# A change to a kernel

A Trainium2 kernel in Tile. Each change is traced through the code before it is run; then its result is given, and at the end why.

## The inputs

From the reference program:

~~~python
D_MODEL = 1024
BATCH = 1
SEQ = 1024
DEPTH = 2
DEC_BATCH = 8
DEC_SEQ = 16
PAST_LEN = 256
CHUNK = 64
HEAD_DIM = 64
N_HEADS_A = 8
BAND_CHUNKS = 8
BAND_PAST = BAND_CHUNKS * CHUNK
MAX_REL = 128
N_HEADS_B = 4
WIDTH_A = N_HEADS_A * HEAD_DIM
WIDTH_B = N_HEADS_B * 2 * HEAD_DIM
ATTN_IN = 3 * WIDTH_A + 3 * WIDTH_B
ATTN_OUT = WIDTH_A + WIDTH_B
CONV_WIDTH = 3
D_FF = -(-8 * D_MODEL // (3 * 256)) * 256
ROPE_THETA = 10000.0
EPS = 1e-6
Q_BLOCK = 128
NEG = -1e30
N_ATTN_LAYERS = (DEPTH + 1) // 2
N_CONV_LAYERS = DEPTH // 2
kernel_name = "chunk_stream_hybrid_band_diff_conv"
_drawn_inputs = setup_inputs
def setup_inputs(seed: int = 0) -> dict:
    key = jax.random.key(seed)
    ks = jax.random.split(key, 32)
    f = jnp.float32
    a_past = min(BAND_PAST, PAST_LEN)
    nrm = lambda k, shape, scale: jax.random.normal(k, shape, f) * scale
    return {
        'x_prompt': nrm(ks[0], (BATCH, SEQ, D_MODEL), 1.0),
        'x_sample': nrm(ks[1], (DEC_BATCH, DEC_SEQ, D_MODEL), 1.0),
        'cache_a_k': nrm(ks[2], (N_ATTN_LAYERS, DEC_BATCH, a_past, N_HEADS_A, HEAD_DIM), 1.0),
        'cache_a_v': nrm(ks[3], (N_ATTN_LAYERS, DEC_BATCH, a_past, N_HEADS_A, HEAD_DIM), 1.0),
        'cache_b_k': nrm(ks[4], (N_ATTN_LAYERS, DEC_BATCH, PAST_LEN, N_HEADS_B, 2, HEAD_DIM), 1.0),
        'cache_b_v': nrm(ks[5], (N_ATTN_LAYERS, DEC_BATCH, PAST_LEN, N_HEADS_B, 2 * HEAD_DIM), 1.0),
        'state_conv': nrm(ks[6], (N_CONV_LAYERS, DEC_BATCH, CONV_WIDTH - 1, D_MODEL), 1.0),
        'norm_mix': 1.0 + nrm(ks[7], (DEPTH, D_MODEL), 0.02),
        'norm_ffn': 1.0 + nrm(ks[8], (DEPTH, D_MODEL), 0.02),
        'norm_final': 1.0 + nrm(ks[9], (D_MODEL,), 0.02),
        'w_attn_in': nrm(ks[10], (N_ATTN_LAYERS, D_MODEL, ATTN_IN), D_MODEL ** -0.5),
        'w_attn_out': nrm(ks[11], (N_ATTN_LAYERS, ATTN_OUT, D_MODEL), ATTN_OUT ** -0.5),
        'rel_bias': nrm(ks[12], (N_ATTN_LAYERS, N_HEADS_A, 2 * MAX_REL + 1), 0.1),
        'lambda_q1': nrm(ks[13], (N_ATTN_LAYERS, HEAD_DIM), 0.1),
        'lambda_k1': nrm(ks[14], (N_ATTN_LAYERS, HEAD_DIM), 0.1),
        'lambda_q2': nrm(ks[15], (N_ATTN_LAYERS, HEAD_DIM), 0.1),
        'lambda_k2': nrm(ks[16], (N_ATTN_LAYERS, HEAD_DIM), 0.1),
        'subln_g': 1.0 + nrm(ks[17], (N_ATTN_LAYERS, 2 * HEAD_DIM), 0.02),
        'w_conv_in': nrm(ks[18], (N_CONV_LAYERS, D_MODEL, 3 * D_MODEL), D_MODEL ** -0.5),
        'conv_w': nrm(ks[19], (N_CONV_LAYERS, CONV_WIDTH, D_MODEL), CONV_WIDTH ** -0.5),
        'w_conv_out': nrm(ks[20], (N_CONV_LAYERS, D_MODEL, D_MODEL), D_MODEL ** -0.5),
        'w_ffn_gate': nrm(ks[21], (DEPTH, D_MODEL, D_FF), D_MODEL ** -0.5),
        'w_ffn_up': nrm(ks[22], (DEPTH, D_MODEL, D_FF), D_MODEL ** -0.5),
        'w_ffn_down': nrm(ks[23], (DEPTH, D_FF, D_MODEL), D_FF ** -0.5),
    }
def setup_inputs(seed=0):
    import zlib
    import numpy as np
    out = dict(_drawn_inputs(seed))
    spreads = {}
    factors = {'norm_ffn': 2.728, 'norm_final': 2.846, 'rel_bias': 7.019, 'subln_g': 3.652}
    for name, (base, spread) in spreads.items():
        noise = np.random.default_rng([zlib.crc32(name.encode()), seed]).standard_normal(out[name].shape)
        drawn = base * np.exp(spread * noise) if base else spread * noise
        out[name] = __import__('jax').numpy.asarray(drawn.astype(out[name].dtype))
    for name, factor in factors.items():
        out[name] = (out[name] * factor).astype(out[name].dtype)
    return out
~~~

## The kernel

This version passes the check below. Parts that the changes do not touch are left out, as marked.

~~~python
import heapq
import math
from contextlib import ExitStack
import numpy as np
import concourse.bass as bass
import concourse.tile as tile
from concourse import mybir
from concourse.masks import make_identity
F32 = mybir.dt.float32
F32R = mybir.dt.float32r
I32 = mybir.dt.int32
AF = mybir.ActivationFunctionType
ALU = mybir.AluOpType
DRAM = bass.MemoryType.DRAM
PSUM = bass.MemoryType.PSUM
P = 128
D = 1024
SEQ = 1024
DB, DS = 8, 16
NS = DB * DS
T = SEQ + NS
NB = 3
BLK = T // NB
KT = D // P
FF = 2816
FT = FF // P
PAST = 256
HD = 64
NHA, NHB = 8, 4
EPS = 1e-6
NEG = -1e30
LAM_INIT = 0.8 - 0.6 * math.exp(-0.0)
NY = 8
CHUNK = 4
PACE = 4.25
LAG = 8
TURN = 6
RBUFS = {"st": 6, "k": 2, "q": 2, "v": 4, "pT": 2, "ot": 2, "kc": 1, "vc": 1, "se": 3, "os": 2, "ks": 1, "qbd": 2, "vn": 1,
         "smask": 1, "bmask": 1, "rb": 3}
GBUFS = ({"bias": 2, "sb": 1, "e": 9}, {"tab": 2, "e": 5})
class Loom:
    def __init__(self):
        self.now, self.n, self.heap = 0, 0, []
    def spawn(self, gen, wait=0):
        self.n += 1
        heapq.heappush(self.heap, (self.now + wait, self.n, gen))
    def step(self):
        self.now += 1
        while self.heap and self.heap[0][0] <= self.now:
            at, n, gen = heapq.heappop(self.heap)
            wait = next(gen, None)
            if wait is not None:
                heapq.heappush(self.heap, (at + wait, n, gen))
    def drain(self):
        while self.heap:
            self.step()
class Banks:
    def __init__(self, tc, name, bufs):
        self.tc, self.name, self.bufs = tc, name, bufs
    def __enter__(self):
        self.stack = ExitStack().__enter__()
        self.pools = {t: self.stack.enter_context(self.tc.tile_pool(name=f"{self.name}{t}", bufs=n, space=PSUM, reuse_waits="tile")) for t, n in self.bufs.items()}
        return self
    def __exit__(self, *a):
        return self.stack.__exit__(*a)
    def tile(self, shape, dt, tag, name):
        return self.pools[tag].tile(shape, dt, tag=tag, name=name)
class K:
    def __init__(self, ctx, tc, i, o):
        self.tc, self.nc, self.i, self.o = tc, tc.nc, i, o
        self.ctx = ctx
        pool = lambda name, bufs, **kw: ctx.enter_context(tc.tile_pool(name=name, bufs=bufs, **kw))
        self.cp = pool("const", 1)
        self.tp = pool("tmp", 2)
        self.dp = pool("scratch", 1, space=DRAM)
        self.n = 0
        self.late = []
    def slot(self, name, shape=(P, T), dt=F32):
        self.n += 1
        return self.yp.tile(list(shape), dt, tag="y", name=f"{name}_{self.n}", bufs=NY)
    def tmp(self, name, shape, dt=F32, bufs=2):
        self.n += 1
        return self.tp.tile(list(shape), dt, tag=name, name=f"{name}_{self.n}", bufs=bufs)
    def get(self, tag, name, shape, dt=F32):
        self.n += 1
        pool, bufs = (self.rp, RBUFS[tag]) if tag in RBUFS else (self.gp, self.gbufs[tag])
        return pool.tile(list(shape), dt, tag=tag, name=f"{name}_{self.n}", bufs=bufs)
    def stage(self, name, dt=F32):
        return self.get("rb" if name == "rb" else "st", name, (P, BLK), dt)
    def early(self, name, dt=F32):
        return self.get({"sq": "ot", "ssq": "se", "diag": "pT", "rb": "rb"}[name], name, (P, BLK), dt)
    def small(self, name, dt=F32):
        self.n += 1
        return self.bp.tile([P, BLK], dt, tag=name, name=f"{name}_{self.n}", bufs=4 if name == "rb" else 2)
    def psum(self, pp, tag, shape=(P, BLK)):
        self.n += 1
        return pp.tile(list(shape), F32, tag=tag, name=f"ps_{tag}_{self.n}")
    def consts(self):
        nc, i, cp = self.nc, self.i, self.cp
        self.ident = cp.tile([P, P], F32, name="ident")
        make_identity(nc, self.ident)
        self.ones = cp.tile([P, P], F32, name="ones")
        nc.vector.memset(self.ones, 1.0)
        self.onesr = cp.tile([P, P], F32R, name="onesr")
        nc.vector.tensor_copy(self.onesr, self.ones)
        self.g = cp.tile([P, 5, KT], F32, name="gains")
        nc.sync.dma_start(self.g, i["gains"])
    def weights(self, src):
        nc = self.nc
        self.n += 1
        n = self.n
        raw = self.wp.tile([P, 8, P], F32, tag="wr", name=f"wr_{n}", bufs=2)
        nc.sync.dma_start(raw, src)
        hi = self.wp.tile([P, 8, P], F32R, tag="wh", name=f"wh_{n}", bufs=self.wbufs)
        lo = self.wp.tile([P, 8, P], F32R, tag="wl", name=f"wl_{n}", bufs=self.wbufs)
        nc.scalar.copy(hi, raw)
        nc.vector.tensor_tensor(lo, raw, hi.bitcast(F32), ALU.subtract)
        return hi, lo
    def mm3(self, ps, pairs, step=None):
        nc = self.nc
        n = len(pairs)
        for j, (wh, wl, xh, xl) in enumerate(pairs):
            nc.tensor.matmul(ps, wh, xh, start=(j == 0), stop=False)
            nc.tensor.matmul(ps, wh, xl, start=False, stop=False)
            nc.tensor.matmul(ps, wl, xh, start=False, stop=(j == n - 1))
            if step is not None:
                step()
        for late in self.late:
            late[0] -= 1
        due = [late for late in self.late if late[0] <= 0]
        self.late = [late for late in self.late if late[0] > 0]
        for late in due:
            late[1]()
    def product(self, ps, w, h, c, step=None):
        self.mm3(ps, [(w[0][:, k, :], w[1][:, k, :], h[k][0][:, c], h[k][1][:, c]) for k in range(KT)], step)
    def begin_norm(self, gi, htile, pp, tag, tmp=None, early=False):
        return {"gi": gi, "h": [None] * KT, "rb": [None] * NB, "acc": [None] * NB, "new": htile, "pp": pp, "tag": tag, "tmp": tmp or self.small, "early": early}
    def norm_tile(self, st, m, b, xb):
        nc = self.nc
        c = slice(b * BLK, (b + 1) * BLK)
        if st["new"] is not None:
            if st["h"][m] is None:
                st["h"][m] = (st["new"]("hh"), st["new"]("hl"))
            hi, lo = st["h"][m]
            gs = self.g[:, st["gi"], m:m + 1]
            if st["early"] and m % 2:
                nc.gpsimd.tensor_scalar(hi[:, c], xb, gs, 1.0, ALU.mult, ALU.mult)
            else:
                nc.scalar.activation(hi[:, c], xb, AF.Copy, scale=gs)
            nc.vector.scalar_tensor_tensor(lo[:, c], xb, gs, hi[:, c].bitcast(F32), ALU.mult, ALU.subtract)
        if not st["early"]:
            self.norm_sum(st, m, b, xb)
    def norm_sum(self, st, m, b, xb):
        nc = self.nc
        tp = st["tmp"]
        sq = tp("sq")
        nc.scalar.activation(sq, xb, AF.Square)
        if st["acc"][b] is None:
            st["acc"][b] = sq
        else:
            acc = tp("ssq")
            eng = nc.vector if (st["early"] and m % 3) or (st["new"] is None and m % 2) else nc.gpsimd
            eng.tensor_tensor(acc, st["acc"][b], sq, ALU.add)
            st["acc"][b] = acc
        if m == KT - 1:
            if st["early"]:
                self.norm_end(st, b)()
            elif b < NB - 1:
                self.late.append([3, lambda: self.late.append([5, self.norm_end(st, b)])])
            elif st["new"] is not None:
                self.late.append([1, lambda: self.late.append([2, self.norm_end(st, b)])])
            else:
                while self.late:
                    self.late.pop(0)[1]()
                self.norm_end(st, b)()
    def norm_end(self, st, b):
        tp = st["tmp"]
        ps = self.sums(st["pp"], st["tag"], st["acc"][b])
        r = self.rstd(ps[:, :3], D, *[self.tmp(t, (P, 3)) for t in "vty"])
        dg = self.diagonals(r, tp)
        def rest():
            q = self.spread(st["pp"], st["tag"], dg)
            rb = st["rb"][b] = tp("rb")
            self.nc.scalar.copy(rb, q)
            if "then" in st:
                st["then"](b, q, rb)
        return rest
    def sums(self, pp, tag, sq):
        ps = self.psum(pp, tag)
        for j in range(3):
            self.nc.tensor.matmul(ps[:, j:j + 1], sq[:, j * P:(j + 1) * P], self.ones[:, 0:1], start=True, stop=True)
        return ps
    def rstd(self, sums, width, v, t, y):
        ve = self.nc.vector
        ve.tensor_scalar(v, sums, 1.0 / width, EPS, ALU.mult, ALU.add)
        ve.tensor_scalar(t.bitcast(I32), v.bitcast(I32), 1, None, ALU.logical_shift_right)
        ve.tensor_scalar(y.bitcast(I32), t.bitcast(I32), -1.0, float(0x5F3759DF), ALU.mult, ALU.add)
        for _ in range(3):
            ve.scalar_tensor_tensor(t, y, -0.5, y, ALU.mult, ALU.mult)
            ve.tensor_tensor(t, t, v, ALU.mult)
            ve.scalar_tensor_tensor(y, t, 1.5, y, ALU.add, ALU.mult)
        return y
    def diagonals(self, r, tp):
# ... lines 204 to 208 left out
        for p in range(2):
            dg = tp("diag", F32R)
            for j in range(3):
                c, by = slice(j * P, (j + 1) * P), parts[:, p, j:j + 1].bitcast(F32)
                if p == 0:
                    nc.scalar.activation(dg[:, c], self.ident, AF.Copy, scale=by)
                else:
                    nc.gpsimd.tensor_scalar(dg[:, c], self.ident, by, 1.0, ALU.mult, ALU.mult)
            out.append(dg)
        return out
    def spread(self, pp, tag, dg):
        ps = self.psum(pp, tag)
        for p in range(2):
            self.nc.tensor.matmul(ps, self.onesr, dg[p], start=(p == 0), stop=(p == 1))
        return ps
    def accumulate(self, pp, x, y, wsrc, last=None, step=None, banks="g"):
        nc = self.nc
        nk = len(y)
        per = 8 // nk
        cut = [slice(b * BLK, (b + 1) * BLK) for b in range(NB)]
        def one(w, m, b):
            mm = m % per
            ps = self.psum(pp, banks[(m * NB + b) % len(banks)], (P, 512))[:, :BLK]
            self.mm3(ps, [(w[0][:, mm * nk + k, :], w[1][:, mm * nk + k, :], y[k][0][:, cut[b]], y[k][1][:, cut[b]]) for k in range(nk)], step)
            nc.vector.tensor_tensor(x[m][:, cut[b]], ps, x[m][:, cut[b]], ALU.add)
        if last is None:
            for mg in range(KT // per):
                w = self.weights(wsrc[mg])
                for m in range(mg * per, (mg + 1) * per):
                    for b in range(NB):
                        one(w, m, b)
        else:
            w = [self.weights(wsrc[mg]) for mg in range(KT // per)]
            for b in range(NB):
                for m in range(KT):
                    one(w[m // per], m, b)
                    last(m, b)
    def split(self, src):
        nc = self.nc
        hi = self.slot("sh", dt=F32R)
        lo = self.slot("sl", dt=F32R)
        nc.scalar.copy(hi, src)
        nc.vector.tensor_tensor(lo, src, hi.bitcast(F32), ALU.subtract)
        return hi, lo
    def lam(self):
        nc, i, cp = self.nc, self.i, self.cp
        lt = self.get("st", "lamin", (P, 4, HD))
        src = i["lam"]
        nc.sync.dma_start(lt, bass.AP(src.tensor, src.offset, [[0, P], [HD, 4], [1, HD]]))
        sm = cp.tile([P, 2], F32, name="lamsm")
        for j in range(2):
# ... lines 260 to 262 left out
        lam = cp.tile([P, 1], F32, name="lam")
# ... lines 264 to 266 left out
        pm = cp.tile([P, 2], F32, name="pm")
        nc.sync.dma_start(pm, i["parity"])
        lc = cp.tile([P, 1], F32, name="lamc")
        nc.vector.tensor_scalar(lc, pm[:, 1:2], lam, pm[:, 0:1], ALU.mult, ALU.add)
        self.lamc = lc
        sg = cp.tile([P, 1], F32, name="sublg")
        nc.sync.dma_start(sg, i["subln"])
        gs = cp.tile([P, 1], F32, name="subls")
        nc.vector.tensor_scalar(gs, sg, 1.0 - LAM_INIT, None, ALU.mult)
        self.gsub = gs
    def tables(self, rb):
        nc, i = self.nc, self.i
        t = [self.get("tab", nm, (P, T)) for nm in ("cos", "sin")]
        self.rot = []
        for b in range(NB):
            c = slice(b * BLK, (b + 1) * BLK)
            for z, nm in zip(t, ("cos", "sin")):
                nc.sync.dma_start(z[:, c], i[nm][:, c])
            nc.vector.tensor_tensor(t[0][:, c], t[0][:, c], rb[b], ALU.mult)
            nc.gpsimd.tensor_tensor(t[1][:, c], t[1][:, c], rb[b], ALU.mult)
            self.rot.append((t[0][:, c], t[1][:, c]))
    def project(self, pp, st, g, ft, loom, order, w, banks=""):
        nc, i = self.nc, self.i
        h = st["h"]
        u = {}
        tag = "e" if banks else "st"
        for n, (kind, b) in enumerate(order):
            if kind not in w:
                w[kind] = self.weights(i["w_in"][12 * g + 4 * kind + ft])
            c = slice(b * BLK, (b + 1) * BLK)
            ps = self.psum(pp, (banks + "g" * len(order))[n], (P, 512))[:, :BLK]
            self.product(ps, w[kind], h, c, loom.step)
            rb = st["rb"][b]
            z = self.get(tag, "z", (P, BLK))
            np_ = BLK if b < 2 else SEQ - 2 * BLK
            if kind == 2:
                nc.vector.tensor_tensor(z, ps, rb, ALU.mult)
                self.out_v(g, ft, b, z)
                loom.spawn(self.token_v(pp, g, u, b, z), 5)
                continue
            if g == 0:
                nc.vector.tensor_tensor(z, ps, rb, ALU.mult)
            else:
                if self.rot is None:
                    self.tables(st["rb"])
                sw = self.get(tag, "sw", (P, BLK))
                for q in range(4):
                    y = (q ^ 1) * 32
                    nc.scalar.copy(sw[q * 32:(q + 1) * 32, :], ps[y:y + 32, :])
                nc.vector.tensor_tensor(z, ps, self.rot[b][0], ALU.mult)
                nc.gpsimd.tensor_tensor(sw, sw, self.rot[b][1], ALU.mult)
                nc.gpsimd.tensor_tensor(z, z, sw, ALU.add)
            hi = self.get("st", "zh", (P, BLK), F32R)
            lo = self.get("st", "zl", (P, BLK), F32R)
            by = 0.125 if kind == 0 else 1.0
            nc.gpsimd.tensor_scalar(hi, z, by, 1.0, ALU.mult, ALU.mult)
            nc.vector.scalar_tensor_tensor(lo, z, by, hi.bitcast(F32), ALU.mult, ALU.subtract)
            pc = slice(b * BLK, b * BLK + np_)
            nc.sync.dma_start(self.qkd[kind][0][g][ft][:, pc], hi[:, :np_].bitcast(F32))
            nc.sync.dma_start(self.qkd[kind][1][g][ft][:, pc], lo[:, :np_].bitcast(F32))
            if kind == 1:
                self.out_k(g, ft, b, z, np_)
            if b == 2:
                zs = z[:, np_:]
                if kind == 1:
                    u["ks"] = self.get("ks", "ks", (P, NS))
                    nc.gpsimd.tensor_scalar(u["ks"], zs, 1.0, 1.0, ALU.mult, ALU.mult)
                else:
                    qb = self.get("qbd", "qbd", (P, DB, 2, DS))
                    nc.gpsimd.memset(qb, 0.0)
                    for half in range(2):
                        d = slice(half * HD, half * HD + HD)
# ... lines 339 to 341 left out
    def token_v(self, pp, g, u, b, z):
        pt = self.psum(pp, "t", (P, 512))
        for j in range(3):
            self.nc.tensor.transpose(pt[:, j * P:(j + 1) * P], z[:, j * P:(j + 1) * P], self.ident)
        self.split_v(g, u, b, pt)
        return
        yield
    def out_k(self, g, ft, b, z, np_):
        nc, o = self.nc, self.o
        first = SEQ - 512 if g == 0 else 0
        dst = o["akp" if g == 0 else "bkp"][ft]
        self.out_cols(dst, z, b, np_, first)
        if b == 2:
            nc.sync.dma_start(o["aks" if g == 0 else "bks"][ft], z[:, np_:])
    def out_v(self, g, ft, b, z):
        nc, o = self.nc, self.o
        first = SEQ - 512 if g == 0 else 0
        np_ = BLK if b < 2 else SEQ - 2 * BLK
        self.out_cols(o["avp" if g == 0 else "bvp"][ft], z, b, np_, first)
        if b == 2:
            nc.sync.dma_start(o["avs" if g == 0 else "bvs"][ft], z[:, np_:])
    def out_cols(self, dst, z, b, np_, first):
        a = max(first, b * BLK)
        e = b * BLK + np_
        if e > a:
            self.nc.sync.dma_start(dst[:, a - first:e - first], z[:, a - b * BLK:np_])
    def split_v(self, g, u, b, pt):
# ... lines 369 to 372 left out
        k = slice(3 * b, 3 * b + nt)
        src = pt[:, :nt * P].rearrange("p (k f) -> p k f", f=P)
        if g == 0:
            for hh in range(2):
                v = u["v"][hh]
                s = src[:, :, hh * HD:(hh + 1) * HD]
                nc.scalar.copy(v[:, k, :HD], s)
                nc.vector.tensor_tensor(v[:, k, HD:], s, v[:, k, :HD].bitcast(F32), ALU.subtract)
        else:
            vh, vl = u["v"]
            nc.scalar.copy(vh[:, k, :], src)
            nc.vector.tensor_tensor(vl[:, k, :], src, vh[:, k, :].bitcast(F32), ALU.subtract)
        if b == 2:
            u["vn"] = self.get("vn", "vn", (P, P))
            nc.scalar.copy(u["vn"], pt[:, nt * P:(nt + 1) * P])
    def load_k(self, g, h):
        nc = self.nc
        ft, rows = h // 2, slice((h % 2) * HD, (h % 2) * HD + HD)
        ks = self.get("k", "k", (P, SEQ), F32R)
        for p in range(2):
            nc.sync.dma_start(ks[p * HD:(p + 1) * HD, :].bitcast(F32), self.qkd[1][p][g][ft, rows, :])
        return ks
    def load_q(self, q, g, h, c):
        nc = self.nc
        ft, rows = h // 2, slice((h % 2) * HD, (h % 2) * HD + HD)
        for p in range(2):
            for half in range(2):
                nc.sync.dma_start(q[half * HD:(half + 1) * HD, p, :].bitcast(F32), self.qkd[0][p][g][ft, rows, c])
# ... lines 401 to 468 left out
    def split_p(self, pt, parts, zero):
        nc = self.nc
        both = self.get("pT", "pT", (P, 2, 512), F32R)
        if zero is not None:
            nc.gpsimd.memset(both[:, :, zero].bitcast(F32), 0.0)
        for c in parts:
            nc.scalar.copy(both[:, 0, c], pt[:, c])
            nc.vector.tensor_tensor(both[:, 1, c], pt[:, c], both[:, 0, c].bitcast(F32), ALU.subtract)
        return both
    def values_a(self, pp, loom, vs, tiles, ft, hh, gr):
# ... lines 479 to 481 left out
        fills = ([0], [1], [2, 3]) if gr == 0 else ([4], [3], [5], [2], [1, 6], [0, 7])
        def out(fill, pos, both, last):
            for kt in fill:
                a, z = pos[kt]
# ... lines 486 to 547 left out
    def sample(self, pp, loom, g, ft, u):
# ... lines 549 to 556 left out
        for half in range(2):
# ... lines 558 to 574 left out
            if g == 1:
                nc.vector.tensor_tensor(rc, rc, self.lamc, ALU.mult)
            nc.gpsimd.tensor_scalar(e, e, rc, 1.0, ALU.mult, ALU.mult)
            yield LAG
            pt = self.psum(pp, "t", (P, 512))[:, :3 * P].rearrange("p (k q) -> p k q", q=P)
# ... lines 580 to 582 left out
            nc.scalar.copy(eT, pt)
            wd = 32
            if g == 1:
                ev = eT.rearrange("p k (b m t) -> p k b m t", b=4, m=2)
                aT = self.get("se", "saT", (P, 3, 4, DS))
                for kt in range(3):
                    nc.vector.tensor_tensor(aT[:, kt], ev[:, kt, :, 0, :], ev[:, kt, :, 1, :], ALU.subtract)
                wd = DS
                eT = aT.rearrange("p k b t -> p k (b t)")
            yield TURN
            po = self.psum(pp, "t", (P, 512))
            kn = 0 if half == 0 else 2
            nc.tensor.matmul(po[:, :4 * wd], u["vn"], eT[:, kn, :], start=True, stop=False, skip_group_check=True)
            for b in range(4):
                c = slice(b * wd, (b + 1) * wd)
                for kt in range(2):
                    nc.tensor.matmul(po[:, c], v[:, b, kt, :], eT[:, old // P + kt, c], start=False, stop=(kt == 1), skip_group_check=True)
# ... lines 600 to 609 left out
    def subln(self, pp, h):
        nc = self.nc
        for b in range(NB):
            c = slice(b * BLK, (b + 1) * BLK)
            o = self.get("st", "ob", (P, BLK))
            nc.sync.dma_start(o, self.od[1][h][:, c])
            sq = self.get("st", "osq", (P, BLK))
            nc.scalar.activation(sq, o, AF.Square)
            yield 11
            ps = self.sums(pp, "t", sq)
            r = self.rstd(ps[:, :3], 2 * HD, *[self.tmp(t, (P, 3)) for t in "vty"])
            dg = self.diagonals(r, self.stage)
# ... lines 622 to 625 left out
    def attention(self, c):
        nc, i, tc = self.nc, self.i, self.tc
        dp = self.dp
        qk = lambda nm, w: dp.tile([4, P, w], F32, name=nm)
        self.qkd = [[[qk(f"s{kind}{p}{g}", SEQ) for g in range(2)] for p in range(2)] for kind in range(2)]
        self.od = [qk(f"o{g}", T) for g in range(2)]
        self.on = qk("on", T)
# ... lines 633 to 635 left out
        pool = lambda st_, name, **kw: st_.enter_context(tc.tile_pool(name=name, bufs=1, reuse_waits="tile", **kw))
        self.wp = pool(right, "w1", side="right")
        self.wbufs = 2
        self.rp = pool(right, "attn", side="right")
        pp = right.enter_context(Banks(tc, "ps1", {"g": 2, "s": 3, "t": 2, "v": 1}))
        group = ExitStack()
        hst = ExitStack()
        hp = pool(hst, "h1")
        def new(name):
            self.n += 1
            return hp.tile([P, T], F32R, tag="h", name=f"{name}_{self.n}", bufs=2 * KT)
        st = self.begin_norm(0, new, pp, "t", self.early, early=True)
        self.gp, self.gbufs = pool(group, "attn1", side="right"), GBUFS[1]
        w0 = {}
        for b in range(NB):
            if b < 2:
                w0[1 - b] = self.weights(i["w_in"][12 + 4 * (1 - b)])
            xs = []
            for m in range(KT):
                xb = self.get(("e", "q", "k", "v")[m % 4], "x0", (P, BLK))
                nc.sync.dma_start(xb, i["xT"][m][:, b * BLK:(b + 1) * BLK])
                self.norm_tile(st, m, b, xb)
                xs.append(xb)
            for m in range(KT):
                self.norm_sum(st, m, b, xs[m])
        self.smask = self.get("smask", "smask", (P, 512))
        nc.sync.dma_start(self.smask, i["smask"])
        self.bmask = self.get("bmask", "bmask", (P, 576))
        nc.gpsimd.memset(self.bmask, 0.0)
        nc.gpsimd.memset(self.bmask[0:HD, 512:576], NEG)
        self.lam()
        def switch():
            group.close()
            self.gp, self.gbufs = pool(group, "attn0", side="right"), GBUFS[0]
            return
            yield
        plain = [(kind, b) for kind in (1, 0, 2) for b in range(NB)]
        for g in (1, 0):
            for ft in range(4):
                order = plain
                if g == 1 and ft == 0:
                    order = [(kind, b) for b in range(NB) for kind in (1, 0)] + plain[6:]
                u = self.project(pp, st, g, ft, loom, order, w0, "ggsssv" if w0 else "")
# ... lines 679 to 691 left out
        for m in range(KT):
            x.append(xp.tile([P, T], F32, tag=f"x{m}", name=f"x_{m}"))
        self.yp = pool(c, "y")
        def heads(src, which):
            out = []
            for h in which:
                hi, lo = self.slot("oh", dt=F32R), self.slot("ol", dt=F32R)
                for b in range(NB):
                    cc = slice(b * BLK, (b + 1) * BLK)
                    t = self.get("st", "o", (P, BLK))
                    nc.sync.dma_start(t, src[h][:, cc])
                    nc.scalar.copy(hi[:, cc], t)
                    nc.vector.tensor_tensor(lo[:, cc], t, hi[:, cc].bitcast(F32), ALU.subtract)
                out.append((hi, lo))
            return out
        y0 = heads(self.on, (0, 1))
        for m in range(KT):
            nc.sync.dma_start(x[m], i["xT"][m])
        y1 = heads(self.on, (2, 3))
        self.accumulate(pp, x, y0, i["w_ao"][2], step=loom.step)
        y0 = heads(self.od[0], (0, 1))
        self.accumulate(pp, x, y1, i["w_ao"][3], step=loom.step)
        loom.drain()
        y1 = heads(self.od[0], (2, 3))
        self.accumulate(pp, x, y0, i["w_ao"][0], banks="gs")
        group.close()
        right.close()
        return x, y1
    def ffn(self, pp, li, x, st, last):
        nc, i = self.nc, self.i
        h = st["h"]
        groups = [list(range(a, min(a + CHUNK, FT))) for a in range(0, FT, CHUNK)]
        for c, fts in enumerate(groups):
            ys = []
            for f in fts:
                wg = self.weights(i["w_gu"][li, f, 0])
                wu = self.weights(i["w_gu"][li, f, 1])
                yh = self.slot("yh", dt=F32R)
                yl = self.slot("yl", dt=F32R)
                for b in range(NB):
                    cs = slice(b * BLK, (b + 1) * BLK)
                    pg = self.psum(pp, "g")
                    self.product(pg, wg, h, cs)
                    pu = self.psum(pp, "g")
                    self.product(pu, wu, h, cs)
                    rb = st["rb"][b]
                    tg = self.small("tg")
                    nc.vector.tensor_tensor(tg, pg, rb, ALU.mult)
                    nc.scalar.activation(tg, tg, AF.Silu)
                    tu = self.small("tu")
                    nc.vector.tensor_tensor(tu, pu, rb, ALU.mult)
                    nc.vector.tensor_tensor(tu, tg, tu, ALU.mult)
                    nc.scalar.copy(yh[:, cs], tu)
                    nc.vector.tensor_tensor(yl[:, cs], tu, yh[:, cs].bitcast(F32), ALU.subtract)
                ys.append((yh, yl))
            self.accumulate(pp, x, ys, i["w_down"][li][c], last if c == len(groups) - 1 else None)
    def conv(self, pp, x, st, last):
        nc, i, o = self.nc, self.i, self.o
        W = SEQ + 2
        SW = DS + 2
        h, rb = st["h"], st["rb"]
        tok = lambda z: z.rearrange("p (b t) -> p b t", t=DS)
        cuts = [slice(b * BLK, (b + 1) * BLK) for b in range(NB)]
        fts = 0
        for nk, wsrc in ((2, i["w_cout"][z]) for z in range(4)):
            ys = []
            for f in range(fts, fts + nk):
                def product(kind, b):
                    ps = self.psum(pp, "g")
                    self.product(ps, w[kind], h, cuts[b])
                    return ps
                cc = self.slot("cc")
                w = {}
                w[1] = self.weights(i["w_cin"][8 + f])
                for b in range(NB):
                    nc.vector.tensor_tensor(cc[:, cuts[b]], product(1, b), rb[b], ALU.mult)
                w[2] = self.weights(i["w_cin"][16 + f])
                xi = self.slot("xi", (P, W + DB * SW))
                xp = xi[:, :W]
                xs = xi[:, W:].rearrange("p (b t) -> p b t", t=SW)
                nc.gpsimd.memset(xp[:, 0:2], 0.0)
                nc.sync.dma_start(xs[:, :, 0:2], i["cstate"][f])
                for b in range(NB):
                    nc.vector.tensor_tensor(cc[:, cuts[b]], product(2, b), cc[:, cuts[b]], ALU.mult)
                    a = b * BLK
                    n = BLK if b < 2 else SEQ - a
                    nc.gpsimd.tensor_tensor(xp[:, 2 + a:2 + a + n], cc[:, a:a + n], rb[b][:, :n], ALU.mult)
                    if b == 2:
                        nc.gpsimd.tensor_tensor(xs[:, :, 2:], tok(cc[:, SEQ:]), tok(rb[b][:, n:]), ALU.mult)
                nc.sync.dma_start(o["cp"][f], xp[:, SEQ:SEQ + 2])
                nc.sync.dma_start(o["cs"][f], xs[:, :, DS:DS + 2])
                cv = cc
                cvs = tok(cv[:, SEQ:])
                tap = [self.cw[:, j, f:f + 1] for j in range(3)]
                nc.gpsimd.tensor_scalar(cv[:, :SEQ], xp[:, 2:], tap[2], 1.0, ALU.mult, ALU.mult)
                nc.gpsimd.tensor_scalar(cvs, xs[:, :, 2:], tap[2], 1.0, ALU.mult, ALU.mult)
                for j in (1, 0):
                    nc.vector.scalar_tensor_tensor(cv[:, :SEQ], xp[:, j:j + SEQ], tap[j], cv[:, :SEQ], ALU.mult, ALU.add)
                    nc.vector.scalar_tensor_tensor(cvs, xs[:, :, j:j + DS], tap[j], cvs, ALU.mult, ALU.add)
                for b in range(NB):
                    nc.gpsimd.tensor_tensor(cv[:, cuts[b]], cv[:, cuts[b]], rb[b], ALU.mult)
                w[0] = self.weights(i["w_cin"][f])
                for b in range(NB):
                    nc.vector.tensor_tensor(cv[:, cuts[b]], product(0, b), cv[:, cuts[b]], ALU.mult)
                ys.append(self.split(cv))
            fts += nk
            self.accumulate(pp, x, ys, wsrc, last if fts == KT else None)
    def run(self):
        nc, i, o, tc = self.nc, self.i, self.o, self.tc
        self.consts()
        c = self.ctx.enter_context(ExitStack())
        x, y = self.attention(c)
        with ExitStack() as c:
            pool = lambda name, **kw: c.enter_context(tc.tile_pool(name=name, bufs=1, side="right", reuse_waits="tile", **kw))
            self.wp = pool("w2")
            self.wbufs = 3
            self.bp = pool("blk")
            hp = pool("h2")
            pp = c.enter_context(Banks(tc, "ps2", {"g": 6, "n": 2}))
            col = lambda t, b: t[:, b * BLK:(b + 1) * BLK]
            def new(name):
                self.n += 1
                return hp.tile([P, T], F32R, tag="h", name=f"{name}_{self.n}", bufs=2 * KT)
            self.cw = self.tmp("convw", (P, 3, KT), bufs=1)
            nc.sync.dma_start(self.cw, i["convw"])
            st1 = self.begin_norm(1, new, pp, "n")
            self.accumulate(pp, x, y, i["w_ao"][1], lambda m, b: self.norm_tile(st1, m, b, col(x[m], b)))
            st2 = self.begin_norm(2, new, pp, "n")
            self.ffn(pp, 0, x, st1, lambda m, b: self.norm_tile(st2, m, b, col(x[m], b)))
            st3 = self.begin_norm(3, new, pp, "n")
            self.conv(pp, x, st2, lambda m, b: self.norm_tile(st3, m, b, col(x[m], b)))
            st4 = self.begin_norm(4, None, pp, "n")
            def final(b, q, rb):
                for m in (6, 7, 0, 1, 2, 3, 4, 5):
                    xb = col(x[m], b)
                    g = self.g[:, 4, m:m + 1]
                    if m > 5:
                        nc.gpsimd.tensor_scalar(xb, xb, g, 1.0, ALU.mult, ALU.mult)
                        nc.gpsimd.tensor_tensor(xb, xb, rb, ALU.mult)
                    else:
                        nc.vector.scalar_tensor_tensor(xb, xb, g, q, ALU.mult, ALU.mult)
                    nc.sync.dma_start(col(o["yT"][m], b), xb)
            st4["then"] = final
            last = lambda m, b: self.norm_tile(st4, m, b, col(x[m], b))
            self.ffn(pp, 1, x, st3, last)
def layouts(inp):
    a = {k: np.asarray(v) for k, v in inp.items()}
    c = np.ascontiguousarray
    cat = np.concatenate
    d = {}
    x = cat([a["x_prompt"].reshape(SEQ, D), a["x_sample"].reshape(NS, D)], 0)
    d["xT"] = c(x.T).reshape(KT, P, T)
    col = lambda v: v.reshape(KT, P).T
    d["gains"] = c(np.stack([col(a["norm_mix"][0]), col(a["norm_ffn"][0]), col(a["norm_mix"][1]), col(a["norm_ffn"][1]), col(a["norm_final"])], 1))
    d["convw"] = c(np.stack([col(a["conv_w"][0, j]) for j in range(3)], 1))
    w = a["w_attn_in"][0]
    d["w_in"] = c(w.reshape(KT, P, 24, P).transpose(2, 1, 0, 3))
    def acc(wm, nk):
        k = wm.shape[0] // P
        per = 8 // nk
        z = wm.reshape(k // nk, nk, P, KT // per, per, P)
        return c(z.transpose(0, 3, 2, 4, 1, 5)).reshape(k // nk, KT // per, P, 8, P)
    d["w_ao"] = acc(a["w_attn_out"][0], 2)
    d["w_cout"] = acc(a["w_conv_out"][0], 2)
    d["w_cin"] = c(a["w_conv_in"][0].reshape(KT, P, 24, P).transpose(2, 1, 0, 3))
    gu = np.stack([a["w_ffn_gate"], a["w_ffn_up"]], 1)
    d["w_gu"] = c(gu.reshape(2, 2, KT, P, FT, P).transpose(0, 4, 1, 3, 2, 5))
    d["w_down4"] = np.stack([acc(a["w_ffn_down"][l][:2560], 4) for l in range(2)])
    d["w_down2"] = np.stack([acc(a["w_ffn_down"][l][2560:], 2) for l in range(2)])
    tab = a["rel_bias"][0]
    def rel(off, nq, nk):
        return tab[:, np.clip(off + np.arange(nq)[:, None] - np.arange(nk)[None, :], -128, 128) + 128]
    d["bias_p"] = c(rel(512, P, 640))
    old, new = rel(PAST, DS, PAST), rel(0, DS, DS)
    rows = lambda z: z.reshape(4, 1, 2, DS, -1).repeat(4, 1).reshape(4, P, -1)
    old, new = rows(old), rows(np.tile(new, (1, 1, DB)))
    d["bias_s"] = c(cat([new[:, :, :P], old, new[:, :, :P]], 2))
    off = np.where(np.arange(P)[:, None] // 32 == np.arange(P)[None, :] // DS, 0.0, NEG).astype(np.float32)
    m = np.full((P, P), NEG, np.float32)
    sm = [m.copy(), m.copy()]
    sm[0][:, :64] = off[:, :64]
    sm[1][:, 64:] = off[:, :64]
    d["smask"] = c(cat([sm[0], np.zeros((P, PAST), np.float32), sm[1]], 1))
    d["lam"] = c(np.stack([a["lambda_q1"][0], a["lambda_k1"][0], a["lambda_q2"][0], a["lambda_k2"][0]]))
    d["subln"] = c(a["subln_g"][0].reshape(P, 1))
    par = (np.arange(P) // DS) % 2
    d["parity"] = c(np.stack([1 - par, par], 1).astype(np.float32))
    pos = cat([np.arange(SEQ), np.tile(PAST + np.arange(DS), DB)]).astype(np.float32)
    inv = (np.float32(10000.0) ** (-np.arange(32, dtype=np.float32) / np.float32(32))).astype(np.float32)
    ang = (pos[None, :] * inv[:, None]).astype(np.float32)
    d["cos"] = c(np.tile(np.cos(ang), (4, 1)).astype(np.float32))
    s = np.sin(ang).astype(np.float32)
    d["sin"] = c(cat([-s, s, -s, s], 0))
    ck = [a["cache_a_k"][0].reshape(2, 4, PAST, 4, P), a["cache_b_k"][0].reshape(2, 4, PAST, 4, P)]
    d["ck"] = c(np.stack([z.transpose(3, 0, 4, 1, 2) for z in ck]))
    cv = [a["cache_a_v"][0].reshape(2, 4, 2, P, 4, P), a["cache_b_v"][0].reshape(2, 4, 2, P, 4, P)]
    d["cv"] = c(np.stack([z.transpose(4, 0, 3, 1, 2, 5) for z in cv]))
    d["cstate"] = c(a["state_conv"][0].transpose(2, 0, 1).reshape(KT, P, DB, 2))
    return d
OUTS = {
    "yT": (KT, P, T), "akp": (4, P, 512), "aks": (4, P, NS), "avp": (4, P, 512), "avs": (4, P, NS),
    "bkp": (4, P, SEQ), "bks": (4, P, NS), "bvp": (4, P, SEQ), "bvs": (4, P, NS),
    "cp": (KT, P, 2), "cs": (KT, P, DB, 2),
}
def results(r):
    c = np.ascontiguousarray
    y = r["yT"].reshape(D, T).T
    kT = lambda z, n: c(z.reshape(512, n).T)
    return (
        c(y[:SEQ]).reshape(1, SEQ, D), c(y[SEQ:]).reshape(DB, DS, D),
# ... lines 902 to 905 left out
        kT(r["bks"], NS).reshape(1, DB, DS, NHB, 2, HD), kT(r["bvs"], NS).reshape(1, DB, DS, NHB, 2 * HD),
        c(r["cs"].reshape(D, DB, 2).transpose(1, 2, 0)).reshape(1, DB, 2, D),
    )
def kernel(**inputs):
    import concourse.bacc as _bacc
    import concourse.tile as _tile
    from concourse.bass_utils import run_bass_kernel_spmd as _run
    d = layouts(inputs)
    nc = _bacc.Bacc("TRN2", target_bir_lowering=False, num_devices=1)
    arrays, i, o = {}, {}, {}
    for name, a in d.items():
        arrays[f"in_{name}"] = a
        i[name] = nc.dram_tensor(f"in_{name}", a.shape, mybir.dt.from_np(a.dtype), kind="ExternalInput").ap()
    for name, shape in OUTS.items():
        o[name] = nc.dram_tensor(f"out_{name}", shape, F32, kind="ExternalOutput").ap()
    i["w_down"] = [[i["w_down4"][l, cc] for cc in range(5)] + [i["w_down2"][l, 0]] for l in range(2)]
    with _tile.TileContext(nc) as tc:
        with ExitStack() as ctx:
            K(ctx, tc, i, o).run()
    r = _run(nc, [arrays], core_ids=[0])
    return results({name: r.results[0][f"out_{name}"] for name in OUTS})
~~~

## The check

Each version is built for the chip and then run in the instruction-level simulator with its race detector on. The run must end, and the outputs must be finite and agree with the reference within bounds. A version can fail by a data race, a semaphore race, a deadlock, NaN or inf, wrong values, a read of memory that it has not written, or a refusal by the build. The simulator fills memory that was never written with NaN and refuses most reads of bytes that still belong to an earlier tile. Tile gives a tile its slot at its first write; tiles of one tag take their slots in the order in which the code first writes them, while other ready work may be reordered; a deadlock over slots is found when the kernel is built. The race detector takes semaphore waits and drains, with what follows from them, as order. Queue order serves between TensorE's matmuls and transposes, except in the row-tile case below; on another engine it does not order a compute instruction's write after an earlier compute instruction's read, whatever the distance. It also counts as data races, when nothing orders them, two engines on one PSUM bank and 32-partition quadrant, reads included; two matmuls from different row tiles of one tiling mode into one bank and quadrant; and two Pool instructions in which different Q7 cores both read or both write the same 16 partitions, the cores being counted from each operand's start partition. A wait on an engine's compute instruction covers its earlier compute instructions. Most reads of SBUF or PSUM bytes last written under another tensor's name are refused, padding included.

## Change 1, to the kernel above

~~~diff
--- before.py
+++ after.py
@@ -31,7 +31,7 @@
 NEG = -1e30
 LAM_INIT = 0.8 - 0.6 * math.exp(-0.0)
 NY = 8
-CHUNK = 4
+CHUNKS = (4, 4, 4, 4, 2, 4)
 PACE = 4.25
 LAG = 8
 TURN = 6
@@ -91,7 +91,7 @@
         return self.get({"sq": "ot", "ssq": "se", "diag": "pT", "rb": "rb"}[name], name, (P, BLK), dt)
     def small(self, name, dt=F32):
         self.n += 1
-        return self.bp.tile([P, BLK], dt, tag=name, name=f"{name}_{self.n}", bufs=4 if name == "rb" else 2)
+        return self.bp.tile([P, BLK], dt, tag=name, name=f"{name}_{self.n}", bufs={"rb": 4, "sq": 3, "ssq": 4}.get(name, 2))
     def psum(self, pp, tag, shape=(P, BLK)):
         self.n += 1
         return pp.tile(list(shape), F32, tag=tag, name=f"ps_{tag}_{self.n}")
@@ -105,14 +105,17 @@
         nc.vector.tensor_copy(self.onesr, self.ones)
         self.g = cp.tile([P, 5, KT], F32, name="gains")
         nc.sync.dma_start(self.g, i["gains"])
-    def weights(self, src):
+    def weights(self, src, spare=None):
         nc = self.nc
         self.n += 1
         n = self.n
         raw = self.wp.tile([P, 8, P], F32, tag="wr", name=f"wr_{n}", bufs=2)
         nc.sync.dma_start(raw, src)
-        hi = self.wp.tile([P, 8, P], F32R, tag="wh", name=f"wh_{n}", bufs=self.wbufs)
-        lo = self.wp.tile([P, 8, P], F32R, tag="wl", name=f"wl_{n}", bufs=self.wbufs)
+        if spare is None:
+            hi = self.wp.tile([P, 8, P], F32R, tag="wh", name=f"wh_{n}", bufs=self.wbufs)
+            lo = self.wp.tile([P, 8, P], F32R, tag="wl", name=f"wl_{n}", bufs=self.wbufs)
+        else:
+            hi, lo = spare("wh", (P, 8, P)), spare("wl", (P, 8, P))
         nc.scalar.copy(hi, raw)
         nc.vector.tensor_tensor(lo, raw, hi.bitcast(F32), ALU.subtract)
         return hi, lo
@@ -159,20 +162,21 @@
             st["acc"][b] = sq
         else:
             acc = tp("ssq")
-            eng = nc.vector if (st["early"] and m % 3) or (st["new"] is None and m % 2) else nc.gpsimd
+            eng = nc.vector if (st["early"] and m % 3) or (st["new"] is None and (m % 2 or m > 5)) else nc.gpsimd
             eng.tensor_tensor(acc, st["acc"][b], sq, ALU.add)
             st["acc"][b] = acc
         if m == KT - 1:
             if st["early"]:
                 self.norm_end(st, b)()
+            elif st["new"] is not None:
+                self.late.append([2, lambda: self.late.append([1, self.norm_end(st, b)])])
             elif b < NB - 1:
-                self.late.append([3, lambda: self.late.append([5, self.norm_end(st, b)])])
-            elif st["new"] is not None:
-                self.late.append([1, lambda: self.late.append([2, self.norm_end(st, b)])])
+                self.late.append([2, lambda: self.late.append([3, self.norm_end(st, b)])])
             else:
+                rest = self.norm_end(st, b)
                 while self.late:
                     self.late.pop(0)[1]()
-                self.norm_end(st, b)()
+                rest()
     def norm_end(self, st, b):
         tp = st["tmp"]
         ps = self.sums(st["pp"], st["tag"], st["acc"][b])
@@ -221,7 +225,7 @@
         for p in range(2):
             self.nc.tensor.matmul(ps, self.onesr, dg[p], start=(p == 0), stop=(p == 1))
         return ps
-    def accumulate(self, pp, x, y, wsrc, last=None, step=None, banks="g"):
+    def accumulate(self, pp, x, y, wsrc, last=None, step=None, banks="g", spare=None):
         nc = self.nc
         nk = len(y)
         per = 8 // nk
@@ -231,14 +235,16 @@
             ps = self.psum(pp, banks[(m * NB + b) % len(banks)], (P, 512))[:, :BLK]
             self.mm3(ps, [(w[0][:, mm * nk + k, :], w[1][:, mm * nk + k, :], y[k][0][:, cut[b]], y[k][1][:, cut[b]]) for k in range(nk)], step)
             nc.vector.tensor_tensor(x[m][:, cut[b]], ps, x[m][:, cut[b]], ALU.add)
-        if last is None:
+        if spare is None:
             for mg in range(KT // per):
                 w = self.weights(wsrc[mg])
                 for m in range(mg * per, (mg + 1) * per):
                     for b in range(NB):
                         one(w, m, b)
+                        if last is not None:
+                            last(m, b)
         else:
-            w = [self.weights(wsrc[mg]) for mg in range(KT // per)]
+            w = [self.weights(wsrc[mg], spare) for mg in range(KT // per)]
             for b in range(NB):
                 for m in range(KT):
                     one(w[m // per], m, b)
@@ -717,11 +723,14 @@
         group.close()
         right.close()
         return x, y1
-    def ffn(self, pp, li, x, st, last):
+    def ffn(self, pp, li, x, st, last, spare=None):
         nc, i = self.nc, self.i
         h = st["h"]
-        groups = [list(range(a, min(a + CHUNK, FT))) for a in range(0, FT, CHUNK)]
-        for c, fts in enumerate(groups):
+        f0 = 0
+        for c, nk in enumerate(CHUNKS):
+            fts = range(f0, f0 + nk)
+            f0 += nk
+            end = f0 == FT
             ys = []
             for f in fts:
                 wg = self.weights(i["w_gu"][li, f, 0])
@@ -744,7 +753,7 @@
                     nc.scalar.copy(yh[:, cs], tu)
                     nc.vector.tensor_tensor(yl[:, cs], tu, yh[:, cs].bitcast(F32), ALU.subtract)
                 ys.append((yh, yl))
-            self.accumulate(pp, x, ys, i["w_down"][li][c], last if c == len(groups) - 1 else None)
+            self.accumulate(pp, x, ys, i["w_down"][li][c], last if end else None, spare=spare if end else None)
     def conv(self, pp, x, st, last):
         nc, i, o = self.nc, self.i, self.o
         W = SEQ + 2
@@ -809,9 +818,9 @@
             hp = pool("h2")
             pp = c.enter_context(Banks(tc, "ps2", {"g": 6, "n": 2}))
             col = lambda t, b: t[:, b * BLK:(b + 1) * BLK]
-            def new(name):
+            def new(name, shape=(P, T)):
                 self.n += 1
-                return hp.tile([P, T], F32R, tag="h", name=f"{name}_{self.n}", bufs=2 * KT)
+                return hp.tile(list(shape), F32R, tag="h", name=f"{name}_{self.n}", bufs=2 * KT)
             self.cw = self.tmp("convw", (P, 3, KT), bufs=1)
             nc.sync.dma_start(self.cw, i["convw"])
             st1 = self.begin_norm(1, new, pp, "n")
@@ -833,7 +842,7 @@
                     nc.sync.dma_start(col(o["yT"][m], b), xb)
             st4["then"] = final
             last = lambda m, b: self.norm_tile(st4, m, b, col(x[m], b))
-            self.ffn(pp, 1, x, st3, last)
+            self.ffn(pp, 1, x, st3, last, new)
 def layouts(inp):
     a = {k: np.asarray(v) for k, v in inp.items()}
     c = np.ascontiguousarray
@@ -856,8 +865,9 @@
     d["w_cin"] = c(a["w_conv_in"][0].reshape(KT, P, 24, P).transpose(2, 1, 0, 3))
     gu = np.stack([a["w_ffn_gate"], a["w_ffn_up"]], 1)
     d["w_gu"] = c(gu.reshape(2, 2, KT, P, FT, P).transpose(0, 4, 1, 3, 2, 5))
-    d["w_down4"] = np.stack([acc(a["w_ffn_down"][l][:2560], 4) for l in range(2)])
-    d["w_down2"] = np.stack([acc(a["w_ffn_down"][l][2560:], 2) for l in range(2)])
+    wd, cut = a["w_ffn_down"], [P * sum(CHUNKS[:z]) for z in range(len(CHUNKS) + 1)]
+    for c_, nk in enumerate(CHUNKS):
+        d[f"w_down{c_}"] = np.stack([acc(wd[l][cut[c_]:cut[c_ + 1]], nk)[0] for l in range(2)])
     tab = a["rel_bias"][0]
     def rel(off, nq, nk):
         return tab[:, np.clip(off + np.arange(nq)[:, None] - np.arange(nk)[None, :], -128, 128) + 128]
@@ -918,7 +928,7 @@
         i[name] = nc.dram_tensor(f"in_{name}", a.shape, mybir.dt.from_np(a.dtype), kind="ExternalInput").ap()
     for name, shape in OUTS.items():
         o[name] = nc.dram_tensor(f"out_{name}", shape, F32, kind="ExternalOutput").ap()
-    i["w_down"] = [[i["w_down4"][l, cc] for cc in range(5)] + [i["w_down2"][l, 0]] for l in range(2)]
+    i["w_down"] = [[i[f"w_down{z}"][l] for z in range(len(CHUNKS))] for l in range(2)]
     with _tile.TileContext(nc) as tc:
         with ExitStack() as ctx:
             K(ctx, tc, i, o).run()
~~~

### Trace

1. The diff, hunk by hunk.
 - `CHUNK` becomes `CHUNKS = (4, 4, 4, 4, 2, 4)`.
 - `small`: pool `bp`, tag `sq` 2→3 buffers, `ssq` 2→4, `rb` stays 4, others 2.
 - `weights` gains `spare`, a source for `hi`/`lo` instead of tags `wh`/`wl`.
 - `norm_sum`: for the final norm, the adds of `m = 6` move to Vector; `late` counts change; the last block calls `norm_end` before emptying `late`.
 - `accumulate`: the loop form now depends on `spare`, not `last`; with `spare` None, `last(m, b)` runs inside the m-outer, b-inner loops.
 - `ffn`: groups from `CHUNKS`; `spare` only at the end group.
 - `new` takes a shape, still pool `hp`, tag `h`, 16 buffers; `new` is passed to the second `ffn`.
 - `layouts` and `kernel`: six `w_down{c}` arrays replace two.

2. Chunk arithmetic. 4+4+4+4+2+4 = 22 = FT, so `end = f0 == FT` holds only at c = 5. For c = 4, the cut is rows 2048 to 2304, 256 rows, k = 2, nk = 2, per = 4. `acc(...)[0]` is (2, P, 8, P); stacked it is (2, 2, P, 8, P), and `[l][mg]` gives (P, 8, P). For c = 5, rows 2304 to 2816 give nk = 4, per = 2, four groups. Indices match `wsrc[mg]` with `KT // per`.

3. Does `spare` take a slot still in use? It is called only in the second `ffn`, after all gate and up products of the last group have been written. Eight tiles `(P, 8, P)` of 4096 bytes fit `h` slots of 4608 bytes. The 16 earlier `h` tiles belong to st3, whose last readers are those products, which do not depend on the new weights. st4 has `new` None, so it takes none. Each `hi` is written whole by `nc.scalar.copy(hi, raw)` and each `lo` whole by the subtract before a matmul reads them. This place closes.

4. Space in phase 2, in bytes per partition: x 8×4608 = 36864; y 8×4704 (the `xi` tile sets the maximum, 1026+144 words, 4680 bytes padded to a multiple of 32) = 37632; h 73728; weights 2×4096 + 6×4096 = 32768; `bp` is (4+3+4+2+2+2) = 17×1536 = 26112. The sum is 207104. The Trainium skill's SBUF page puts usable space at about 208 KiB, 212992. The rest is about 5,700, against printed constants of about 1.9 KiB and temporaries of a few hundred bytes. Tiles in the left-out part of `diagonals` and `lam` are unseen. By the printed lines it fits.

5. `late` counts for st1. After (7,0) `[2, ...]` is appended; mm3 (7,1) and (7,2) bring it to 0, which runs `norm_end` and queues `rest` with 1. The next phase's first product writes rb[0]; the second writes rb[1]; the third writes rb[2]. In `ffn`, `rb = st["rb"][b]` is read after two products, so b = 0 finds its tile, and later b do too. In `conv`, `product(1, b)` is evaluated before `rb[b]`, so product b runs `rest` for b just in time. No None operand reaches an instruction.

6. The final norm. `last` there goes through the b-outer branch, as `spare` is set. For b = 0, the two delays need 2+3 mm3 calls, and eight follow before b = 1 ends. At b = 2, `norm_end` issues sums and diagonals, then pending items run, then `rest()`. The two `n` banks suffice: `sums` are consumed by `rstd` before `spread` needs them. The adds moved to Vector have SBUF operands, which is legal.

7. The m-outer loop with three live sums. Question: do `sq` and `ssq` have enough slots when `last` is called b-inner? The first such call is `self.accumulate(pp, x, y, i["w_ao"][1], lambda m, b: self.norm_tile(st1, ...))`, with `spare` None; nk = 2, per = 4.
 - m = 0, b = 0: `sq = tp("sq")`, `nc.scalar.activation(sq, xb, AF.Square)`; `st["acc"][0]` is None, so `st["acc"][b] = sq`. Slot 1 of `sq`.
 - m = 0, b = 1: slot 2, held as `acc[1]`.
 - m = 0, b = 2: slot 3, held as `acc[2]`. All three slots are now full, and none has had its reader.
 - m = 1, b = 0: a fourth `sq` tile; its first write, the Square, needs a slot.

8. Which instruction frees a slot? The only reader of the first tile is `eng.tensor_tensor(acc, st["acc"][b], sq, ALU.add)` at m = 1, b = 0. That add also reads the fourth tile. The second tile is freed by the add at m = 1, b = 1, which reads the fifth `sq`; the third by the add at b = 2, which reads the sixth. Tiles of one tag are first written in code order, so the fifth and sixth cannot precede the fourth. Thus the Square waits on the add, and the add waits on the Square.

9. Can anything break that circle? `sq` is requested as `self.bp.tile(..., tag=name, bufs={"rb": 4, "sq": 3, ...})`, three for this tag. st1 passes no `tmp`, so `tp` is `self.small`; `early` is False, so `norm_tile` itself calls `norm_sum`. No other `sq` tile precedes in `bp`, and reordering cannot run the add before its input is written. The earlier b-outer order held one sum: its two slots served m = 0 and m = 1, and the add released both. Four slots would be the least here.

10. The `ssq` tag: at m = 1 three tiles, at m = 2, b = 0 the fourth, whose add reads and then frees the first; four is enough. The missing fourth belongs to `sq`. The same circle would recur for st2 and st3.

11. Weighing. Layouts, `spare`, late counts and operands hold on the printed lines. The wait circle over `sq` is certain on every schedule and is reached while slots are given at build, before any simulated value. A space refusal is the only thing that could be met sooner, and the sum does not point to it. The forecast is a slot deadlock at the Square of m = 1, b = 0 in st1.

Verdict before the run: it deadlocks (chance of passing: 3 in 100).

### Result

The version deadlocked.

~~~text
DeadlockException: Deadlock detected!
Tile sq_2021_8789 (needed by I-8790, InstActivation from kernel.py::160) is waiting for a slot of tag 'sq' of pool 'blk' (bufs=3); all of that tag's slots are held by sq_2013_8751, sq_2015_8763, sq_2017_8775.
Tile ps_g_2143_9398 (needed by I-9399, InstMatmult from kernel.py::126) is waiting for a slot of tag 'g' of pool 'ps2g' (bufs=6); all of that tag's slots are held by ps_g_2107_9135, ps_g_2117_9195, ps_g_2129_9263, ps_g_2132_9293, ps_g_2135_9326, ps_g_2136_9351.
Tile wh_2156_9580 (needed by I-9582, InstTensorCopy from kernel.py::119) is waiting for a slot of tag 'wh' of pool 'w2' (bufs=3); all of that tag's slots are held by wh_2139_9386, wh_2140_9392, wh_2155_9574.
Tile wr_2172_9766 (needed by I-9767, InstDMACopy from kernel.py::113) is waiting for a slot of tag 'wr' of pool 'w2' (bufs=2); all of that tag's slots are held by wr_2156_9578, wr_2171_9760.
If the tiles on a line above must be live at the same time, raise bufs= for their tag or give some of them another tag.
  line 932, in kernel: with _tile.TileContext(nc) as tc:
~~~

## Trying a fix

Steps 7 to 9 found this fault. In the message's first line, sq_2021_8789 is the fourth square, for m = 1, b = 0; sq_2013_8751, sq_2015_8763 and sq_2017_8775 are the three partial sums that fill bufs=3. The tag needs a fourth slot.

~~~diff
--- before.py
+++ after.py
@@ -92,5 +92,5 @@
     def small(self, name, dt=F32):
         self.n += 1
-        return self.bp.tile([P, BLK], dt, tag=name, name=f"{name}_{self.n}", bufs={"rb": 4, "sq": 3, "ssq": 4}.get(name, 2))
+        return self.bp.tile([P, BLK], dt, tag=name, name=f"{name}_{self.n}", bufs={"rb": 4, "sq": 4, "ssq": 4}.get(name, 2))
     def psum(self, pp, tag, shape=(P, BLK)):
         self.n += 1
~~~

The fourth Square now finds a slot, and its add releases two, so st1, st2 and st3 proceed. Pool blk grows by 1536 bytes, bringing the counted total to 208640 of about 208 KiB and leaving about 4,200 for constants and temporaries. A second risk is diag with two slots: norm_end of block 1 is written before block 0's rest, but that spread depends on none of the waiting writes and may be scheduled first. Both risks look small. Chance of passing: 89 in 100.

The patched version passed the check.

The run confirms that with four `sq` slots the version builds, ends and agrees with the reference; that covers the forecast's space and `diag` risks for this build. The patched version was not run on a chip. For the check the patch cures the fault: it adds a slot and no ordering, keeps every part of the change, and gives up 1536 bytes per partition. `small` serves st1 to st4, so no second place needs mending.

## Why change 1 failed

Rule, from the check's text and the message: a tile takes its slot at its first write and waits while its tag has none free, so a tag needs as many slots as it has tiles held up to the write that leads to the first release.

Before the change, a phase that carried a norm ran with b outermost in `accumulate`. One sum was open at a time, and two slots served: the stored square and the incoming one.

On a chip. The build stops while the instructions are being ordered, so no program exists and nothing reaches a chip.

The trace in hindsight. Steps 7 to 9 decided the case, and the message bears them out. Recounted, step 4's sum stands: 36864 + 37632 + 73728 + 32768 + 26112 = 207104; it leaned on left-out lines of `diagonals` and `lam`. The patched version adds 1536 bytes and builds, so that doubt is settled for it. Step 10's four `ssq` slots, step 5's `late` counts and step 3's `spare` slots also stand in the patched version, which passed. Step 10's remark that the circle recurs for st2 and st3 follows from the code, but no run showed it: the message lists st1's tile.

To carry over. When a loop interchange leaves several running sums open at once, count per tag the tiles held before the first instruction that frees one, plus the one being written, and compare with `bufs`. Here that is three blocks plus one, so four.
